# Adaptive-norm transformer block with stick-breaking, forgetting and latent attention plus feed-forward

A Trainium2 kernel in raw Bass, and a series of changes to it. Each change is traced through the code, then its result is given.

The kernel streams 362 weight units of two 128-row tiles through `raw`. ACT's `hi` rounds each unit into `w_hi`, then `lo` on Pool (units below `B_FF`) or the vector engine (the rest) writes the remainder to `w_lo`. `raw` sits on an `ExitStack` that closes before `w_lo` is allocated with the same shape, so `w_lo` lies over it. PE adds high and low products in PSUM and raises `unit_used` at each unit's last matmul. That count gates the refill of `raw` and the reuse of `w_hi`. The modulation tiles stream beside the weights on the sync engine's queue, ordered by `ada_full` and `ada_done`, while attention, output projection and feed-forward follow one another with norms between them.

## The inputs

The reference program's inputs, by name, type and shape:

~~~text
x: float32 [1, 256, 2048]
c: float32 [1, 2048]
w_ada: float32 [1, 2048, 12288]
b_ada: float32 [1, 12288]
norm_mix: float32 [1, 2048]
w_in: float32 [1, 2048, 3912]
q_norm: float32 [1, 512]
w_uq: float32 [1, 512, 1536]
kv_norm: float32 [1, 256]
w_ukv: float32 [1, 256, 2048]
b_forget: float32 [1, 8]
out_norm: float32 [1, 2048]
w_out: float32 [1, 2048, 2048]
norm_ffn: float32 [1, 2048]
w_ff1: float32 [1, 2048, 8192]
w_ff2: float32 [1, 8192, 2048]
final_norm: float32 [2048]
~~~

## The kernel

This version passes the check below. Parts that the changes do not touch are left out, as marked.

~~~python
from contextlib import ExitStack
import numpy as np
import concourse.bass as bass
from concourse import mybir
P = 128
D, S, FF = 2048, 256, 8192
EPS = 1e-6
KT = D // P
H, QL, KVL, NOPE, ROPE, VD = 8, 512, 256, 128, 64, 128
DH = 64
CHUNK, ROPE_BASE = 64, 10000.0
MASKED = -1e30
BW = 512
UK = 2
UC = UK * BW
RING = 6
LOADS = 9
LAG = RING
U_IN = 8 * (KT // UK)
U_UQ, U_UKV = 3 * (QL // P // UK), 4 * (KVL // P // UK)
U_LAT = U_UQ + U_UKV
LAT_ENDS = [1, 3, 5, 6, 7, 8, 9]
U_OUT = (D // BW) * (KT // UK)
HALF = FF // 2 // P
U_FF1 = (FF // 2 // BW) * (KT // UK)
U_FF2 = (D // BW) * (HALF // UK)
B_LAT = U_IN
B_OUT = B_LAT + U_LAT
B_FF = B_OUT + U_OUT
UNITS = B_FF + 2 * (U_FF1 + U_FF2)
ADA = 4
SH_A, SC_A, G_A, SH_M, SC_M, G_M = range(6)
PARTS = (1, 1, 2, 2, 2)
PART_AT = (0, 1, 2, 4, 6, 8)
BLOCKS = 8
V_BLOCKS = (4, 7)
A_GA, A_SHM, A_SCM, A_GM, A_END = 64, 96, 128, 160, 192
A_EARLY = 18
A_X, A_OUT = A_GA + A_EARLY, A_GA + A_EARLY + 48
WIDE = 7
A_WIDE = A_GA - A_GA % WIDE
def ada_of(a):
# ... lines 43 to 49 left out
def ada_part(a):
    return a - A_GA if a < A_X else a - A_X if a < A_OUT else a - A_OUT + A_EARLY
def ada_slot(a):
    return a % WIDE if a < A_WIDE else (a - A_WIDE) % ADA
def ada_round(a):
    return a // WIDE + 1 if a < A_WIDE else A_WIDE // WIDE + (a - A_WIDE) // ADA + 1
def ada_before(a):
    return a - WIDE if a < A_WIDE + ADA else a - ADA
ADA_STOPS = ((8, 9, 10, 12, 14, 16, 17, 18, 19), (19, 21, 23, 25, 27, 29, 31, 32, 32),
             (32, 35, 38, 41, 44, 46, 48, 48, 48), (48, 51, 54, 57, 60, 62, 64, 64, 64),
             (64, 67, 70, 73, 75, 77, 78, 80, 82))
USE_XS = 0
USE_IN = 1
USE_LST = 37
USE_OUT = 42
USE_FFN = 46
USE_FF1A, USE_FF2A, USE_FF1B, USE_FF2B, USE_END = 47, 55, 59, 67, 71
READY_XS, READY_ROT, READY_FFN, READY_END = 1, 2, 3, 4
R_MIX, R_CQ, R_CKV, R_O, R_FFN = 0, 8, 10, 11, 19
C_C, C_B, C_MIX, C_FFN, C_OUT, C_FIN, C_QN, C_KVN, C_BF, C_ONE, C_ID = np.cumsum(
    [0, D // P, 6 * KT, KT, KT, KT, KT, QL // P, KVL // P, 1, P]).tolist()
C_END = C_ID + P
K_ROT, K_COS, K_SIN, K_TRI, K_NEG, K_SEL, K_BF = np.cumsum([0, P, S, S, P, P, H]).tolist()
K_END = K_BF + 4 * P // 2
F32, F32R, BF16 = mybir.dt.float32, mybir.dt.float32r, mybir.dt.bfloat16
ALU, ACT, AX = mybir.AluOpType, mybir.ActivationFunctionType, mybir.AxisListType
SOFT, HEADS = 2 * H, 3 * H
AT_SB, AT_FX, AT_ML = 0, H, 2 * H
LAT_OF = ((0, 1), (2, 3), (4, 5), (6,), (7,), (8,), (9,))
TURN_LAG, WEIGH_LAG = 2, 3
STEPS = H + SOFT + WEIGH_LAG
OUT_BLOCK = (0, 0, 1, 1, 0, 0, 1, 1, 0, 0, 0, 0, 1, 1, 1, 1) + 8 * (2,) + 8 * (3,)
OUT_K = (0, 1, 0, 1, 2, 3, 2, 3, 4, 5, 6, 7, 4, 5, 6, 7) + 2 * tuple(range(8))
OUT_ENDS = (12, 16, 24, 32)
def ada_at(t):
    if t < H:
        return range(A_X + 7 * t // 2, A_X + 7 * (t + 1) // 2)
    at = lambda i: A_X + 28 + 20 * min(15, i) // 15
    return range(at(t - H), at(t - H + 1))
def ada_out(j):
    at = lambda i: A_OUT + (A_GM - A_OUT) * min(25, max(0, i - 4)) // 25
    return range(at(j), at(j + 1))
T_CQ, T_CKV, T_KR, T_F = 0, 4, 6, 7
def hybrid_block(nc, xt_in, cols_in, consts_in, w_ada, weights, out):
    ctx = ExitStack()
    with ctx:
        def sb(name, shape, dt=F32, at=ctx):
            return at.enter_context(nc.sbuf_tensor(name, shape, dt))
        def sem(name):
            return ctx.enter_context(nc.semaphore(name))
        with ExitStack() as r:
            raw = sb("raw", [P, LOADS, UK, BW], F32, r)
        w_lo = sb("w_lo", [P, LOADS, UK, BW], F32R)
        w_hi = sb("w_hi", [P, RING, UK, BW], F32R)
        xT = sb("xT", [P, KT, S])
        ada = sb("ada", [P, ADA, D // 2])
        c_rep = sb("c_rep", [P, D])
        tmp = sb("tmp", [P, 4, S])
        tmp2 = sb("tmp2", [P, 4, S])
        cols = sb("cols", [P, C_END])
        mod = sb("mod", [P, 6, KT])
        c_act = sb("c_act", [P, KT])
        gain = sb("gain", [P, KT])
        plus_one = sb("plus_one", [P, 2 * KT])
        half_sum = sb("half_sum", [P, 2])
        part_sum = sb("part_sum", [P, 6 * KT])
        rstd = sb("rstd", [P, 2, S])
        small = sb("small", [P, KT])
        row = sb("row", [P, 2, HEADS])
        hss = sb("hss", [P, 2, HEADS])
        hy = sb("hy", [P, 2, HEADS])
        ht = sb("ht", [P, 2, HEADS])
        mx = sb("mx", [P, SOFT, 2])
        with ExitStack() as r:
            q_nope = sb("q_nope", [P, H, S], F32, r)
            k_nope = sb("k_nope", [P, H, S], F32, r)
            q_rope = sb("q_rope", [P, H // 2, S], F32, r)
            foxA = sb("foxA", [P, S], F32, r)
# ... lines 128 to 130 left out
        hT = sb("hT", [P, KT, 2, S], F32R)
        with ExitStack() as r:
            pT = sb("pT", [P, 8, S], F32, r)
            with ExitStack() as v:
                qk = sb("qk", [P, 16, S], F32, v)
            oT = sb("oT", [P, 8, 2, S], F32R, r)
            v_sb = sb("v_sb", [P, 2, BW], F32, r)
            v_fx = sb("v_fx", [P, 2, BW], F32, r)
            consts = sb("consts", [P, K_END + 56], F32, r)
            with ExitStack() as v:
                xn = sb("xn", [P, KT, S], F32, v)
            o_tok = sb("o_tok", [P, 2, D], F32, r)
            with ExitStack() as v:
                lat = sb("lat", [P, 6, 2, S], F32R, v)
            with ExitStack() as v:
                ada_more = sb("ada_more", [P, WIDE - ADA, D // 2], F32, v)
                pt = sb("pt", [P, 2, 3 * P], F32, v)
                el = sb("el", [P, 2, 3 * P], F32, v)
                sp = sb("sp", [P, 2, 3 * P], F32, v)
        act = sb("act", [P, HALF, 2, S], F32R)
        ssq = sb("ssq", [P, 4, S])
# ... lines 152 to 160 left out
        def scratch(t):
            return t[:, :, :].rearrange("p a b -> p (a b)")
        probs = [scratch(tmp)[:, i * 384:i * 384 + 384] for i in range(2)]
        ps = [ctx.enter_context(nc.psum_tensor(f"ps{i}", [P, 4, 512], F32)) for i in range(2)]
        ld_cols, ld_const, ld_out = sem("ld_cols"), sem("ld_const"), sem("ld_out")
        ld_x = [sem(f"ld_x{i}") for i in range(4)]
        raw_full = [sem(f"raw_full{i}") for i in range(LOADS)]
        ada_full = [sem(f"ada_full{i}") for i in range(WIDE)]
        hi_done = sem("hi_done")
        lo_pool, lo_vec = sem("lo_pool"), sem("lo_vec")
        unit_used = sem("unit_used")
        psum_ready = sem("psum_ready")
        psum_free = sem("psum_free")
# ... lines 174 to 213 left out
        def split(use):
            if USE_OUT <= use < USE_FFN:
                return (ps[0][:, 2:4, :], ps[1][:, 0:2, :])[(use - USE_OUT) % 2]
            return ps[use % 2][:, 0:2, :]
        def quarters(banks):
            return banks.rearrange("p b (h t) -> p (b h) t", h=2)
        def set_of(use):
            return quarters(split(use))
        latents = ps[0][:, 0:2, :]
        def in_use(p, b):
            return USE_IN + 8 * p + b + (1 if USE_IN + 8 * p + b >= USE_LST else 0)
        def lo_ready(u):
            return (lo_pool, u + 1) if u < B_FF else (lo_vec, u - B_FF + 1)
        crep_ps = [ps[h][:, 2:4, :].rearrange("p b n -> p (b n)") for h in range(2)]
        def part_dest(b):
            if b in V_BLOCKS:
                return v_sb[:, :, :] if b == V_BLOCKS[0] else v_fx[:, :, :]
            if b < 2:
                return pT[:, 4 * b:4 * b + 4, :]
            at = 4 * (b - 2) - (4 if b > V_BLOCKS[0] else 0)
            return qk[:, at:at + 4, :]
        def part_psum(b, use):
            return split(use) if b in V_BLOCKS else set_of(use)
        def ada_in_part(p, b):
            return range(ADA_STOPS[p][b], ADA_STOPS[p][b + 1])
        def ada_room(a):
            slot = ada_slot(a)
            return ada[:, slot, :] if slot < ADA else ada_more[:, slot - ADA, :]
        def scaled(n):
            return n - 16 if n >= R_FFN else n - 8
        def z_bank(i):
            return ps[1][:, i % 3, :]
        def score_bank(j):
            return (ps[1][:, 0, :], ps[1][:, 1, :], ps[0][:, 0, :])[j % 3]
        def out_group(j):
            return j // 4 if j < H else 2 + (j - H) // 2
        def group_bank(g):
            return ps[1][:, 2 + g % 2, :]
        def soft_place(j):
            return AT_FX + j
        def late_bank(pair):
            return ps[0][:, 1, :] if pair < 4 else ps[0][:, pair % 2, :]
        @block.sync
        def _(sp):
            def load_unit(u):
                slot = u % LOADS
                if u >= LOADS:
                    sp.wait_ge(unit_used, u - LOADS + 1)
                sp.dma_start(raw[:, slot, :, :].rearrange("p k n -> p (k n)"),
                             weights[u, :, :]).then_inc(raw_full[slot], 16)
            def load_ada(a):
                if a >= WIDE:
                    sp.wait_ge(ada_done, ada_before(a) + 1)
                sp.dma_start(ada_room(a), w_ada[a, :, :]).then_inc(ada_full[ada_slot(a)], 16)
            sp.dma_start(cols[:, :], cols_in).then_inc(ld_cols, 16)
            load_ada(0)
            for b in range(4):
                sp.dma_start(xT[:, 4 * b:4 * b + 4, :].rearrange("p k t -> p (k t)"),
                             xt_in[:, 4 * b * S:(4 * b + 4) * S]).then_inc(ld_x[b], 16)
            for a in range(1, 7):
                load_ada(a)
            u, ahead = 0, 7
            for _ in range(LOADS - 1):
                load_unit(u)
                u += 1
                if ahead < WIDE + 5:
                    load_ada(ahead)
                    ahead += 1
            for p, n in enumerate(PARTS):
                if p + 2 == len(PARTS):
                    sp.dma_start(consts[:, 0:K_END], consts_in).then_inc(ld_const, 16)
                for b in range(BLOCKS):
                    stop = ada_in_part(p, b).stop
                    room = stop + (WIDE if stop + WIDE <= A_WIDE else ADA) - 1
                    for _ in range(n):
                        if ahead < room:
                            load_ada(ahead)
                            ahead += 1
                        load_unit(u)
                        u += 1
                    while ahead < room:
                        load_ada(ahead)
                        ahead += 1
            for t in range(STEPS):
                while ahead < ada_at(t).stop + ADA:
                    load_ada(ahead)
                    ahead += 1
                for _ in LAT_OF[t] if t < len(LAT_OF) else ():
                    load_unit(u)
                    u += 1
            load_unit(u)
            u += 1
            for j in range(U_OUT):
                load_unit(u)
                u += 1
                while ahead < ada_out(j).stop + ADA:
                    load_ada(ahead)
                    ahead += 1
            for j in range(UNITS - u):
                load_unit(u + j)
                if j % 2 == 1 and A_GM + j // 2 + ADA < A_END:
                    load_ada(A_GM + j // 2 + ADA)
            for j in range(4):
                sp.wait_ge(result_ready, 4 * j + 4)
                src = (tmp, tmp2, sq, ssq)[j]
                sp.dma_start(out[:, 4 * j * S:(4 * j + 4) * S], scratch(src)).then_inc(ld_out, 16)
            sp.wait_ge(ld_out, 64)
        @block.scalar
        def _(sc):
            def hi(u):
                sc.wait_ge(raw_full[u % LOADS], 16 * (u // LOADS + 1))
                if u >= RING:
                    sc.wait_ge(unit_used, u - RING + 1)
                sc.activation(w_hi[:, u % RING, :, :], raw[:, u % LOADS, :, :], ACT.Copy).then_inc(hi_done, 1)
            def square(blocks, it, blk, added):
                sc.wait_ge(x_new, 4 * blocks + 8 * it)
                if added:
                    sc.wait_ge(ssq_done, added)
                sc.activation(sq[:, :, :], xT[:, blk:blk + 4, :], ACT.Square).then_inc(sq_done, 1)
            def square_tiles(blocks, added):
                sc.wait_ge(ssq_done, added)
                for n in range(4):
                    sc.wait_ge(x_new, 4 * blocks - 3 + n)
                    sc.activation(sq[:, n, :], xT[:, KT - 4 + n, :], ACT.Square).then_inc(sq_done, 1)
            def rough(n, halves=1):
                sc.wait_ge(mean_done, n)
                sc.activation(y0[:, 0:halves, :], rstd[:, 0:halves, :], ACT.Ln).then_inc(ln_step, 1)
                sc.wait_ge(ln_step, n)
                sc.activation(y0[:, 0:halves, :], y0[:, 0:halves, :], ACT.Exp, scale=-0.5).then_inc(root_done, 1)
# ... lines 343 to 368 left out
            for b in range(4):
                sc.wait_ge(ld_x[b], 16)
                sc.activation(squares[b][:, :, :], xT[:, 4 * b:4 * b + 4, :], ACT.Square).then_inc(sq_done, 1)
            hi(0)
            rough(1)
            mix_operand(0)
            for u in range(1, RING):
                hi(u)
            u = RING
            for p, n in enumerate(PARTS):
                for b in range(BLOCKS):
                    for _ in range(n):
                        hi(u)
                        u += 1
                    if p == 0:
                        sc.wait_ge(unit_used, b + 1)
                        sc.activation(part_dest(b), part_psum(b, in_use(0, b)), ACT.Copy).then_inc(part_done, 1)
                        sc.wait_ge(part_done, b + 1)
# ... lines 387 to 416 left out
            dests = [q_nope[:, 0:4, :], q_nope[:, 4:8, :], rope_raw[:, :, :], k_nope[:, 0:4, :],
                     k_nope[:, 4:8, :], v_mla[:, :, 0:BW], v_mla[:, :, BW:2 * BW]]
            def read_latent(n):
                sc.wait_ge(unit_used, B_LAT + LAT_OF[n][-1] + 1)
                src = latents if n >= 5 else quarters(latents)
                sc.activation(dests[n], src, ACT.Copy, scale=(NOPE + ROPE) ** -0.5 if n < 3 else 1.0)\
                    .then_inc(latent_read, 1)
# ... lines 424 to 433 left out
            def stick_probs(i):
                sc.wait_ge(sums_done, i + 1)
                if i >= 2:
                    sc.wait_ge(out_ready, i - 1)
                sc.activation(pt[:, i % 2, :], z_bank(i)[:, 0:3 * P], ACT.Exp).then_inc(stick_ready, 1)
# ... lines 439 to 449 left out
            def copy_pt(j):
                sc.wait_ge(probs_turned, j + 1)
                sc.wait_ge(out_ready, H - 1 + j)
                sc.activation(pt[:, j % 2, :], score_bank(j)[:, 0:3 * P], ACT.Copy).then_inc(probs_copied, 1)
            def square_outputs(n):
# ... lines 455 to 459 left out
                c = (H * VD, H * VD + H * DH, 0, H * VD // 2)[n]
                sc.activation(scratch(tmp2).rearrange("p (q c) -> p q c", q=2), o_tok[:, :, c:c + BW],
                              ACT.Square).then_inc(out_squared, 1)
            def head_rough(n, at, count):
                sc.wait_ge(head_step, (1, 5, 9)[n])
                sc.activation(hy[:, :, at:at + count], hss[:, :, at:at + count], ACT.Ln).then_inc(head_ln, 1)
                sc.wait_ge(head_ln, 2 * n + 1)
                sc.activation(hy[:, :, at:at + count], hy[:, :, at:at + count], ACT.Exp, scale=-0.5).then_inc(head_ln, 1)
            def out_hi(pair):
                sc.wait_ge(out_turned, pair + 1)
                for k in range(2):
                    kt = (2 * pair + k + 8) % KT
                    dst = oT[:, kt - 8, 0, :] if pair < 4 else hT[:, kt, 0, :]
                    ins = sc.activation(dst, late_bank(pair)[:, k * S:(k + 1) * S], ACT.Copy,
                                        scale=cols[:, C_OUT + kt:C_OUT + kt + 1])
                ins.then_inc(op_hi, 1)
            for t in range(STEPS):
# ... lines 477 to 480 left out
                if 1 <= t < H:
                    for v in LAT_OF[t - 1]:
                        hi(B_LAT + LAG + v)
                if 1 <= t <= H:
                    stick_probs(t - 1)
# ... lines 486 to 494 left out
                if t == H + 5:
                    head_rough(0, AT_SB, H)
                if t in (H + 10, H + 11):
                    out_hi(t - H - 10)
                if t == H + 12:
                    square_outputs(1)
                if t == H + 14:
                    head_rough(1, AT_FX, H)
                if t == H + 16:
                    square_outputs(2)
                if t == H + 17:
                    hi(B_OUT + LAG + 0)
            out_hi(2)
            hi(B_OUT + LAG + 1)
            out_hi(3)
            hi(B_OUT + LAG + 2)
            square_outputs(3)
            hi(B_OUT + LAG + 3)
            head_rough(2, AT_ML, H)
            sc.wait_ge(c_kept, 2)
            sc.activation(crep_ps[1], c_rep[:, D // 2:D], ACT.Copy).then_inc(c_back, 1)
            for j in range(4, 7):
                hi(B_OUT + LAG + j)
            out_hi(4)
            out_hi(5)
            out_hi(6)
            out_hi(7)
            for j in range(7, U_OUT):
                hi(B_OUT + LAG + j)
                if j in (13, 17, 25):
                    b = (13, 17, 25).index(j)
                    square(b + 1, 0, 4 * b, b)
            square_tiles(4, 3)
            rough(3)
            for j in range(8):
                if j == 0:
                    sc.wait_ge(ada_done, A_GM)
                operand_hi(R_FFN + j, hT[:, 2 * j:2 * j + 2, :, :], mod[:, SH_M, 2 * j:2 * j + 2])
            for half in range(2):
                base = B_FF + half * (U_FF1 + U_FF2)
                use1 = (USE_FF1A, USE_FF1B)[half]
                for it in range(4):
                    for b in range(2):
                        for j in range(8):
                            hi(base + LAG + 16 * it + 8 * b + j)
                        sc.wait_ge(unit_used, base + 8 * b + 8 + 16 * it)
                        sc.wait_ge(squared, 8 * half + b + 2 * it)
                        sc.activation(tmp[:, :, :], set_of(use1 + b + 2 * it), ACT.Relu).then_inc(relu_done, 1)
                        sc.wait_ge(relu2, 8 * half + b + 1 + 2 * it)
                        sc.activation(act[:, 4 * b + 8 * it:4 * b + 8 * it + 4, 0, :], tmp2[:, :, :],
                                      ACT.Copy).then_inc(act_hi, 1)
                def down(it, last=False):
                    for b in range(2):
                        for j in range(16):
                            if not (last and b == 1 and j >= 16 - LAG):
                                hi(base + U_FF1 + LAG + 32 * it + 16 * b + j)
                        if last and b == 1:
                            square_tiles(12, 6)
                        elif half == 1:
                            square(8 + b + 1, it, 4 * b + 8 * it, 3 + b + 2 * it)
                if half == 0:
                    for it in range(2):
                        down(it)
                else:
                    down(0)
                    down(1, last=True)
            rough(4)
        @block.gpsimd
        def _(gp):
            def add_squares(n):
                gp.wait_ge(sq_done, n)
                gp.tensor_tensor(ssq[:, :, :], ssq[:, :, :], sq[:, :, :], ALU.add).then_inc(ssq_done, 1)
            def lo(u):
                slot = u % LOADS
                gp.wait_ge(hi_done, u + 1)
                gp.tensor_tensor(w_lo[:, slot, :, :], raw[:, slot, :, :], w_hi[:, u % RING, :, :].bitcast(F32),
                                 ALU.subtract).then_inc(lo_pool, 1)
            gp.memset(pT[:, 0, :], 1.0).then_inc(warm_ready, 1)
            y, t, r = y0[:, 0, :], tmp2[:, 0, :], rstd[:, 0, :]
            gp.wait_ge(root_done, 1)
            gp.tensor_tensor(t, y, y, ALU.mult).then_inc(first_newton, 1)
            gp.wait_ge(first_newton, 1)
            gp.tensor_tensor(t, t, r, ALU.mult).then_inc(first_newton, 1)
            gp.wait_ge(first_newton, 2)
            gp.tensor_scalar(t, t, -0.5, 1.5, ALU.mult, ALU.add).then_inc(first_newton, 1)
            gp.wait_ge(first_newton, 3)
            gp.tensor_tensor(r, t, y, ALU.mult).then_inc(rstd_ready, 1)
            gp.wait_ge(rstd_ready, 1)
            for k in range(2):
                gp.tensor_tensor(xn[:, 2 * k:2 * k + 2, :], xT[:, 2 * k:2 * k + 2, :],
                                 rstd[:, 0, :].unsqueeze(1).to_broadcast([P, 2, S]), ALU.mult).then_inc(xn_first, 1)
            for u in range(U_IN + 4):
                lo(u)
            gp.wait_ge(unit_used, U_IN)
            gp.memset(foxA[:, :], 0.0).then_inc(fox_filled, 1)
            gp.memset(foxG[:, :], 0.0).then_inc(fox_filled, 1)
            gp.wait_ge(fox_filled, 2)
            gp.memset(foxA[32:32 + H, :], 1.0).then_inc(fox_filled, 1)
            gp.wait_ge(fox_filled, 3)
            gp.memset(foxG[0:H, :], 1.0).then_inc(fox_filled, 1)
            gp.wait_ge(fox_filled, 4)
            def fox_operand(n):
                if n >= 2:
                    gp.wait_ge(scores_done, H + n - 1)
                gp.tensor_scalar(foxB[:, n % 2, :], foxG[:, :], consts[:, K_SEL + n:K_SEL + n + 1], None,
                                 ALU.mult).then_inc(fox_b_ready, 1)
            cos4 = consts[:, K_COS:K_COS + S].unsqueeze(1).to_broadcast([P, 4, S])
            for v in range(4, 10):
                lo(B_LAT + v)
            gp.wait_ge(neg_f_ready, 1)
            fox_operand(0)
            fox_operand(1)
            gp.wait_ge(latent_read, 3)
            gp.tensor_tensor(q_rope[:, :, :], rope_raw[:, :, :], cos4, ALU.mult).then_inc(rope_term, 1)
            for v in range(10, 10 + LAG):
                lo(B_LAT + v)
            gp.wait_ge(rope_turned, 1)
            gp.wait_ge(rope_term, 1)
            gp.tensor_tensor(q_rope[:, :, :], q_rope[:, :, :], tmp2[:, :, :], ALU.add).then_inc(rope_done, 1)
            for n in range(2, H):
                fox_operand(n)
            for n, at in enumerate((AT_SB, AT_FX)):
                gp.wait_ge(head_scaled, n + 1)
                for q in range(2):
                    o = o_tok[:, q, H * VD + n * BW:H * VD + (n + 1) * BW].rearrange("p (h d) -> p h d", d=DH)
                    gp.tensor_tensor(o, o, hss[:, q, at:at + H].unsqueeze(2).to_broadcast([P, H, DH]),
                                     ALU.mult).then_inc(normed, 1)
            for j in range(U_OUT - LAG):
                lo(B_OUT + LAG + j)
                if j == 8:
                    gp.memset(ssq[:, :, :], 0.0).then_inc(zeroed, 1)
                    gp.wait_ge(zeroed, 1)
                if j in (14, 18, 25):
                    add_squares(6 + (14, 18, 25).index(j) + 1)
            gp.wait_ge(rstd_ready, 3)
            gp.memset(ssq[:, :, :], 0.0).then_inc(zeroed, 1)
            gp.wait_ge(zeroed, 2)
            for b in range(3):
                add_squares(13 + b + 1)
        @block.vector
        def _(ve):
            def lo(u):
                slot = u % LOADS
                ve.wait_ge(hi_done, u + 1)
                ve.tensor_tensor(w_lo[:, slot, :, :], raw[:, slot, :, :], w_hi[:, u % RING, :, :].bitcast(F32),
                                 ALU.subtract).then_inc(lo_vec, 1)
            def ada_tile(a):
                room = ada_room(a)
                g, kt, half = ada_of(a)
                if A_GA <= a < A_GM:
                    m = ada_part(a)
                    second = a >= A_OUT or A_X <= a < A_X + A_EARLY
                    part, c = part_sum[:, m:m + 1], crep_ps[half]
                else:
                    second = half == 1
                    part, c = half_sum[:, a % 2:a % 2 + 1], crep_ps[half] if a < A_GA else c_rep[:, half * D // 2:(half + 1) * D // 2]
                bias = cols[:, C_B + KT * g + kt:C_B + KT * g + kt + 1] if g not in (SC_A, SC_M) else \
                    plus_one[:, kt:kt + 1] if g == SC_A else plus_one[:, KT + kt:KT + kt + 1]
                ve.wait_ge(ada_full[ada_slot(a)], 16 * ada_round(a))
                if a >= 2:
                    ve.wait_ge(ada_done, a - 1)
                ve.tensor_tensor_reduce(out=room, in0=room, scale=1.0,
                                        scalar=part if second else bias, in1=c, op0=ALU.mult, op1=ALU.add,
                                        accum_out=mod[:, g, kt:kt + 1] if second else part
                                        ).then_inc(ada_done, 1)
            def mean(use, bank, half, width):
                return ve.tensor_scalar(rstd[:, half, :], ps[use % 2][:, bank, 0:S], 1.0 / width, EPS,
                                        ALU.mult, ALU.add)
            def invert(n, halves=1):
                y, t, r = y0[:, 0:halves, :], tmp2[:, 0:halves, :], rstd[:, 0:halves, :]
# ... lines 665 to 673 left out
            def make_gain(g, c, k0, n, last):
                ve.wait_ge(ada_done, last + 1)
                ve.tensor_tensor(gain[:, k0:k0 + n], mod[:, g, k0:k0 + n], cols[:, c + k0:c + k0 + n],
                                 ALU.mult).then_inc(gain_ready, 1)
            def slot_of(n):
                return tmp[:, 2 * (n % 2):2 * (n % 2) + 2, :]
            def scaled_pair(n, src, g, half):
                if n >= 2:
                    ve.wait_ge(op_lo, n - 1)
                for k in range(2):
                    ins = ve.scalar_tensor_tensor(out=slot_of(n)[:, k, :], in0=src[:, k, :], scalar=g[:, k:k + 1],
                                                  in1=rstd[:, half, :], op0=ALU.mult, op1=ALU.mult)
                ins.then_inc(t_ready, 1)
# ... lines 687 to 697 left out
            def norm_t(r0, j):
                scaled_pair(r0 + j, xT[:, 2 * j:2 * j + 2, :], gain[:, 2 * j:2 * j + 2], 0)
            def norm_lo(r0, shift, j):
                operand_lo(r0 + j, hT[:, 2 * j:2 * j + 2, :, :], mod[:, shift, 2 * j:2 * j + 2])
            def add_block(p, b):
# ... lines 703 to 705 left out
                ve.wait_ge(part_done, 8 if p == 1 else 8 * (p - 1) + b + 1)
                ve.wait_ge(unit_used, 8 * PART_AT[p] + PARTS[p] * (b + 1))
                ve.tensor_tensor(dst, dst, part_psum(b, use), ALU.add).then_inc(part_done, 1)
                ve.wait_ge(part_done, 8 * p + b + 1)
                ve.sem_inc(psum_free, 1)
            def gate_block(use, used, step, blocks, blk, g, it):
                ve.wait_ge(unit_used, used + step * it)
                for n in range(4):
                    x = xT[:, blk + n, :]
# ... lines 715 to 731 left out
            def mix_gain(j):
                ve.wait_ge(ada_done, 8 * j + 8)
                for k in range(2 * j, 2 * j + 2):
                    ins = ve.tensor_scalar(gain[:, k:k + 1], mod[:, SC_A, k:k + 1],
                                           cols[:, C_MIX + k:C_MIX + k + 1], None, ALU.mult)
                ins.then_inc(gain_ready, 1)
            def mix_lo(j):
                ve.wait_ge(op_hi, j + 1)
                ve.tensor_tensor(hT[:, 2 * j:2 * j + 2, 1, :], tmp[:, 2 * (j % 2):2 * (j % 2) + 2, :],
                                 hT[:, 2 * j:2 * j + 2, 0, :].bitcast(F32), ALU.subtract).then_inc(op_lo, 1)
            def latent_means():
# ... lines 743 to 749 left out
                ve.wait_ge(ld_const, 16)
                ve.tensor_tensor(sp[:, 0, 0:S], pT[:, T_KR, :], consts[:, K_COS:K_COS + S], ALU.mult).then_inc(kr_term, 1)
                ve.wait_ge(kr_turned, 1)
                ve.tensor_tensor(sp[:, 1, 0:S], banks[:, 1, 0:S], consts[:, K_SIN:K_SIN + S],
                                 ALU.mult).then_inc(kr_term, 1)
                ve.wait_ge(kr_term, 2)
                ve.sem_inc(psum_free, 1)
                ve.tensor_tensor(pT[:, T_KR, :], sp[:, 0, 0:S], sp[:, 1, 0:S], ALU.add).then_inc(rope_done, 1)
            def normed_tiles(b):
                ve.tensor_tensor(xn[:, 4 * b:4 * b + 4, :], xT[:, 4 * b:4 * b + 4, :],
                                 rstd[:, 0, :].unsqueeze(1).to_broadcast([P, 4, S]), ALU.mult).then_inc(xn_rest, 1)
# ... lines 761 to 823 left out
            def softplus(i):
                ve.wait_ge(ln_done, i + 1)
                if i >= 2:
                    ve.wait_ge(sums_done, i - 1)
                ve.scalar_tensor_tensor(out=sp[:, i % 2, :], in0=z_bank(i)[:, 0:3 * P], scalar=0.0,
                                        in1=el[:, i % 2, :], op0=ALU.max, op1=ALU.add).then_inc(softplus_done, 1)
            def soft_max(j):
                s = score_bank(j)
                ve.wait_ge(scores_done, H + j + 1)
                ve.tensor_reduce(mx[:, j, 0:1], s[:, 0:P], AX.X, ALU.max, negate=True).then_inc(max_done, 1)
                ve.tensor_reduce(mx[:, j, 1:2], s[:, P:3 * P], AX.X, ALU.max, negate=True).then_inc(max_done, 1)
# ... lines 835 to 844 left out
            def sum_outputs(n):
                at, heads = ((AT_SB, 8), (AT_FX, 8), (AT_ML, 4), (AT_ML + 4, 4))[n]
                ve.wait_ge(out_squared, n + 1)
                ve.tensor_reduce(hss[:, :, at:at + heads],
                                 scratch(tmp2).rearrange("p (q h d) -> p q h d", q=2, h=heads), AX.X,
                                 ALU.add).then_inc(out_summed, 1)
            def head_mean(n, at, count, feats):
                h, r, t = hss[:, :, at:at + count], row[:, :, at:at + count], ht[:, :, at:at + count]
                ve.scalar_tensor_tensor(out=t, in0=r, scalar=EPS, in1=r, op0=ALU.mult,
                                        op1=ALU.mult).then_inc(head_step, 1)
                ve.wait_ge(head_step, n)
                return ve.scalar_tensor_tensor(out=h, in0=h, scalar=1.0 / feats, in1=t, op0=ALU.mult, op1=ALU.add)
# ... lines 857 to 934 left out
            def gate_out(b):
                gate_block(USE_OUT + b, B_OUT + OUT_ENDS[b], 0, b, 4 * b, G_A, 0)
            for j in range(U_OUT):
                for a in ada_out(j):
                    ada_tile(a)
                if j >= U_OUT - LAG:
                    lo(B_FF + j - U_OUT + LAG)
                if j in (12, 16, 24):
                    gate_out((12, 16, 24).index(j))
            gate_out(3)
            make_gain(SC_M, C_FFN, 0, KT, A_GM - 1)
# ... lines 946 to 956 left out
            for half in range(2):
                base = B_FF + half * (U_FF1 + U_FF2)
                use1 = (USE_FF1A, USE_FF1B)[half]
                for it in range(8):
                    for j in range(8):
                        lo(base + LAG + 8 * it + j)
                        if half == 0 and j == 1 and it == 0:
                            ve.wait_ge(c_kept, 2)
# ... lines 965 to 981 left out
                def down(it, last=False):
                    for b in range(2):
                        for j in range(16):
                            if not (last and b == 1 and j >= 16 - LAG):
                                lo(base + U_FF1 + LAG + 32 * it + 16 * b + j)
                        gate_block(use2 + b + 2 * it, base + U_FF1 + 16 * b + 16, 32, 4 + 4 * half + b,
                                   4 * b + 8 * it, G_M, it)
                if half == 0:
                    for it in range(2):
                        down(it)
                else:
                    down(0)
                    down(1, last=True)
            ve.wait_ge(psum_ready, READY_END)
            mean(USE_END, 0, 0, D).then_inc(mean_done, 1)
            invert(4)
            for k in range(KT):
                dst = (tmp, tmp2, sq, ssq)[k // 4]
                ve.scalar_tensor_tensor(out=dst[:, k % 4, :], in0=xT[:, k, :], scalar=cols[:, C_FIN + k:C_FIN + k + 1],
                                        in1=rstd[:, 0, :], op0=ALU.mult, op1=ALU.mult).then_inc(result_ready, 1)
        @block.tensor
        def _(pe):
            def take(use):
                if use >= 1:
                    pe.wait_ge(psum_free, use)
            def unit(u, banks, rhs, kt0, ready, first, last):
                slot, low = u % RING, w_lo[:, u % LOADS, :, :]
                acc = quarters(banks)
                pe.wait_ge(*ready)
                pe.wait_ge(hi_done, u + 1)
                for k in range(UK):
                    for n in range(4):
                        w = w_hi[:, slot, k, n * P:(n + 1) * P]
                        for half in range(2):
                            pe.matmul(acc[:, n, :], w, rhs[:, kt0 + k, half, :],
                                      start=first and k == 0 and n % 2 == 0 and half == 0, stop=False,
                                      skip_group_check=True)
                pe.wait_ge(*lo_ready(u))
                for k in range(UK):
                    for n in range(4):
                        ins = pe.matmul(acc[:, n, :], low[:, k, n * P:(n + 1) * P], rhs[:, kt0 + k, 0, :],
                                        start=False, stop=last and k == UK - 1, skip_group_check=True)
                ins.then_inc(unit_used, 1)
            def turned_unit(u, acc, lhs, kt0, ready, first, last):
                slot, low = u % RING, w_lo[:, u % LOADS, :, :]
                pe.wait_ge(*ready)
                pe.wait_ge(hi_done, u + 1)
                for k in range(UK):
                    for t in range(2):
                        for half in range(2):
                            pe.matmul(acc[:, t, :], lhs[:, kt0 + k, half, t * P:(t + 1) * P], w_hi[:, slot, k, :],
                                      start=first and k == 0 and half == 0, stop=False, skip_group_check=True)
                pe.wait_ge(*lo_ready(u))
                for k in range(UK):
                    for t in range(2):
                        ins = pe.matmul(acc[:, t, :], lhs[:, kt0 + k, 0, t * P:(t + 1) * P], low[:, k, :],
                                        start=False, stop=last and k == UK - 1, skip_group_check=True)
                ins.then_inc(unit_used, 1)
            def product(u0, units, use, rhs, kt0, ready, turned=False):
                take(use)
                for j in range(units):
                    (turned_unit if turned else unit)(u0 + j, split(use), rhs, kt0 + UK * j, ready(j), j == 0,
                                                      j == units - 1)
            def residual_sums(use, bank, added, squares):
                s = ps[use % 2][:, bank, 0:S]
                pe.wait_ge(ssq_done, added)
                for k in range(4):
                    pe.matmul(s, ones, ssq[:, k, :], start=(k == 0), stop=False)
                for k in range(4):
                    pe.wait_ge(sq_done, squares + k + 1)
                    ins = pe.matmul(s, ones, sq[:, k, :], start=False, stop=(k == 3))
                ins.then_inc(psum_ready, 1)
            def keep_warm(n):
                for _ in range(n):
                    pe.matmul(ps[1][:, 0, 0:S], pT[:, 0, 0:P], pT[:, 0, :], start=True, stop=True)
# ... lines 1057 to 1093 left out
            def latent(n):
# ... lines 1095 to 1099 left out
                for j, v in enumerate(units):
                    (turned_unit if n >= 5 else unit)(B_LAT + v, latents, lat, (0 if n < 3 else 4) + UK * j,
                                                      (op_lo, R_CQ + j + 1 if n < 3 else R_CKV + 1),
                                                      j == 0, j == len(units) - 1)
            def rotate_queries():
                pe.wait_ge(latent_read, 7)
                for b in range(2):
                    ins = pe.matmul(latents[:, b, :], consts[:, K_ROT:K_ROT + P],
                                    rope_raw[:, 2 * b:2 * b + 2, :], start=True, stop=True)
                ins.then_inc(psum_ready, 1)
# ... lines 1110 to 1124 left out
            def stick_sums(i):
                z, e = z_bank(i), sp[:, i % 2, :]
                triangle, minus = consts[:, K_TRI:K_TRI + P], consts[:, K_NEG:K_NEG + P]
                pe.wait_ge(softplus_done, i + 1)
# ... lines 1129 to 1132 left out
            def weigh(o, p, v, d):
                pe.matmul(o[:, 0:d], p[:, 0:P], v[:, 0, :], start=True, stop=True)
                pe.matmul(o[:, d:2 * d], p[:, P:2 * P], v[:, 0, :], start=True, stop=False)
                return pe.matmul(o[:, d:2 * d], p[:, 2 * P:3 * P], v[:, 1, :], start=False, stop=True)
# ... lines 1137 to 1168 left out
            def turn(j):
                pe.wait_ge(probs_ready, j + 1)
                for b in range(3):
                    ins = pe.transpose(score_bank(j)[:, b * P:(b + 1) * P], probs[j % 2][:, b * P:(b + 1) * P], ident)
                ins.then_inc(probs_turned, 1)
# ... lines 1174 to 1197 left out
            def out_unit(j):
# ... lines 1199 to 1203 left out
                if j == 2:
                    pe.wait_ge(probs_copied, SOFT)
                unit(B_OUT + j, split(USE_OUT + b), oT if k < 4 else hT, 2 * (k % 4), (op_lo, R_O + k + 1),
                     k == 0, k == 7)
            for t in range(STEPS):
# ... lines 1209 to 1230 left out
                if t in (H + 17, H + 18):
                    out_turn(t - H - 15)
            for j in range(2, U_OUT):
                if j in (7, 8):
                    out_turn(2 * j - 10)
# ... lines 1236 to 1248 left out
def feature_columns(v):
    return np.asarray(v).reshape(-1, P).T
def shape_constants():
    c = np.zeros((P, K_END), np.float32)
    m = np.arange(P)
    low = m % ROPE < ROPE // 2
    c[m[low] + ROPE // 2, K_ROT + m[low]] = -1.0
    c[m[~low] - ROPE // 2, K_ROT + m[~low]] = 1.0
    inv = np.float32(ROPE_BASE) ** (-np.arange(0, ROPE, 2, dtype=np.float32) / np.float32(ROPE))
    ang = np.arange(S, dtype=np.float32)[None, :] * inv[m % (ROPE // 2)][:, None]
# ... lines 1259 to 1270 left out
def units_of(w):
    k, n = w.shape
    return w.reshape(k // (UK * P), UK, P, n // BW, BW).transpose(3, 0, 2, 1, 4).reshape(-1, P, UC)
def kernel(x, c, w_ada, b_ada, norm_mix, w_in, q_norm, w_uq, kv_norm, w_ukv, b_forget,
           out_norm, w_out, norm_ffn, w_ff1, w_ff2, final_norm):
    import concourse.bacc as bacc
    from concourse.bass_utils import run_bass_kernel_spmd
    f32 = np.float32
# ... lines 1279 to 1285 left out
    ukv = w_ukv.reshape(KVL, H, NOPE + VD)
    parts = [w_in[UK * P * at:UK * P * (at + n)] for at, n in zip(PART_AT, PARTS)]
    parts += [
        uq[:, :, :NOPE].reshape(QL, -1), uq[:, :, NOPE:].reshape(QL, -1),
# ... lines 1290 to 1311 left out
    aps = [nc.dram_tensor(f"in_{n}", v.shape, F32, kind="ExternalInput").ap() for n, v in arrays.items()]
    y = nc.dram_tensor("y", (P, KT * S), F32, kind="ExternalOutput").ap()
# ... lines 1314 to 1318 left out
~~~

## The check

Each version is built for the chip and then run in the instruction-level simulator with its race detector on. The run must end, and the outputs must be finite and agree with the reference within bounds. A version can fail by a data race (a PSUM bank conflict among them), a semaphore race, a deadlock, NaN or inf, wrong values, a read of memory that it has not written, or a refusal by the build. The simulator fills memory that was never written with NaN and refuses most reads of bytes that still belong to an earlier tile.

## Change 1, to the kernel above

~~~diff
--- before.py
+++ after.py
@@ -13,8 +13,8 @@
 BW = 512
 UK = 2
 UC = UK * BW
-RING = 6
-LOADS = 9
+RING = 4
+LOADS = 7
 LAG = RING
 U_IN = 8 * (KT // UK)
 U_UQ, U_UKV = 3 * (QL // P // UK), 4 * (KVL // P // UK)
@@ -97,9 +97,8 @@
             return at.enter_context(nc.sbuf_tensor(name, shape, dt))
         def sem(name):
             return ctx.enter_context(nc.semaphore(name))
-        with ExitStack() as r:
-            raw = sb("raw", [P, LOADS, UK, BW], F32, r)
-        w_lo = sb("w_lo", [P, LOADS, UK, BW], F32R)
+        raw = sb("raw", [P, LOADS, UK, BW])
+        w_lo = sb("w_lo", [P, RING, UK, BW], F32R)
         w_hi = sb("w_hi", [P, RING, UK, BW], F32R)
         xT = sb("xT", [P, KT, S])
         ada = sb("ada", [P, ADA, D // 2])
@@ -258,7 +257,7 @@
             def load_unit(u):
                 slot = u % LOADS
                 if u >= LOADS:
-                    sp.wait_ge(unit_used, u - LOADS + 1)
+                    sp.wait_ge(*lo_ready(u - LOADS))
                 sp.dma_start(raw[:, slot, :, :].rearrange("p k n -> p (k n)"),
                              weights[u, :, :]).then_inc(raw_full[slot], 16)
             def load_ada(a):
@@ -565,9 +564,9 @@
                 gp.wait_ge(sq_done, n)
                 gp.tensor_tensor(ssq[:, :, :], ssq[:, :, :], sq[:, :, :], ALU.add).then_inc(ssq_done, 1)
             def lo(u):
-                slot = u % LOADS
+                slot = u % RING
                 gp.wait_ge(hi_done, u + 1)
-                gp.tensor_tensor(w_lo[:, slot, :, :], raw[:, slot, :, :], w_hi[:, u % RING, :, :].bitcast(F32),
+                gp.tensor_tensor(w_lo[:, slot, :, :], raw[:, u % LOADS, :, :], w_hi[:, slot, :, :].bitcast(F32),
                                  ALU.subtract).then_inc(lo_pool, 1)
             gp.memset(pT[:, 0, :], 1.0).then_inc(warm_ready, 1)
             y, t, r = y0[:, 0, :], tmp2[:, 0, :], rstd[:, 0, :]
@@ -624,8 +623,8 @@
                 if j == 8:
                     gp.memset(ssq[:, :, :], 0.0).then_inc(zeroed, 1)
                     gp.wait_ge(zeroed, 1)
-                if j in (14, 18, 25):
-                    add_squares(6 + (14, 18, 25).index(j) + 1)
+                if j in (14, 18, 26):
+                    add_squares(6 + (14, 18, 26).index(j) + 1)
             gp.wait_ge(rstd_ready, 3)
             gp.memset(ssq[:, :, :], 0.0).then_inc(zeroed, 1)
             gp.wait_ge(zeroed, 2)
@@ -634,9 +633,9 @@
         @block.vector
         def _(ve):
             def lo(u):
-                slot = u % LOADS
+                slot = u % RING
                 ve.wait_ge(hi_done, u + 1)
-                ve.tensor_tensor(w_lo[:, slot, :, :], raw[:, slot, :, :], w_hi[:, u % RING, :, :].bitcast(F32),
+                ve.tensor_tensor(w_lo[:, slot, :, :], raw[:, u % LOADS, :, :], w_hi[:, slot, :, :].bitcast(F32),
                                  ALU.subtract).then_inc(lo_vec, 1)
             def ada_tile(a):
                 room = ada_room(a)
@@ -1005,7 +1004,7 @@
                 if use >= 1:
                     pe.wait_ge(psum_free, use)
             def unit(u, banks, rhs, kt0, ready, first, last):
-                slot, low = u % RING, w_lo[:, u % LOADS, :, :]
+                slot, low = u % RING, w_lo[:, u % RING, :, :]
                 acc = quarters(banks)
                 pe.wait_ge(*ready)
                 pe.wait_ge(hi_done, u + 1)
@@ -1023,7 +1022,7 @@
                                         start=False, stop=last and k == UK - 1, skip_group_check=True)
                 ins.then_inc(unit_used, 1)
             def turned_unit(u, acc, lhs, kt0, ready, first, last):
-                slot, low = u % RING, w_lo[:, u % LOADS, :, :]
+                slot, low = u % RING, w_lo[:, u % RING, :, :]
                 pe.wait_ge(*ready)
                 pe.wait_ge(hi_done, u + 1)
                 for k in range(UK):
~~~

The change gives `raw` and `w_lo` separate storage, with `LOADS` at 7 and `RING` at 4, makes `load_unit` wait on `lo_ready(u - LOADS)`, and moves the third `add_squares` to `j == 26`. Two things are to be checked: whether that wait covers every read of the `raw` slot being refilled, and whether the `hi_done` wait in `lo` keeps `w_lo` slots unwritten until their matmuls finish.

`load_unit(u)` refills slot `u % 7` of `raw`, which unit `u - 7` filled. That slot has two readers: `hi`, which raises `hi_done`, and `lo`, which raises `lo_pool` or `lo_vec` and starts only after `hi_done` reaches its unit plus one. PE reads `w_lo`, now separate storage. `lo_ready(u - LOADS)` picks the counter of the engine that ran that `lo`: Pool raises `lo_pool` 68 + 6 + 4 + 28 = 106 times, once per unit below `B_FF`, and `lo_vec` counts from there. The wait covers both reads.

`lo(u)` overwrites the slot that unit `u - 4` read. `hi(u)` waits for `unit_used` at `u - RING + 1`, raised by that unit's last low matmul, and the Trainium skill's page "TensorE: Matmul & The Clock Gate" states that matmuls complete in program order. So `hi_done` at `u + 1` follows those reads.

The three buffers take 28 + 16 + 16 = 60 KiB per partition, equal to the earlier 36 + 24. `range(U_OUT - LAG)` is `range(28)`, which contains 26. Each later loop of loads starts two units earlier and looks back two units less, so a load waits for the `lo` of the unit whose matmuls the load at its place awaited before.

Verdict: it passes the check.

Result: the version passed the check.

## Change 2, to the kernel above

~~~diff
--- before.py
+++ after.py
@@ -624,8 +624,8 @@
                 if j == 8:
                     gp.memset(ssq[:, :, :], 0.0).then_inc(zeroed, 1)
                     gp.wait_ge(zeroed, 1)
-                if j in (14, 18, 25):
-                    add_squares(6 + (14, 18, 25).index(j) + 1)
+                if j in (14, 18, 26):
+                    add_squares(6 + (14, 18, 26).index(j) + 1)
             gp.wait_ge(rstd_ready, 3)
             gp.memset(ssq[:, :, :], 0.0).then_inc(zeroed, 1)
             gp.wait_ge(zeroed, 2)
~~~

The change moves the third of the `add_squares` calls in the gpsimd loop over output units from `j == 25` to `j == 26`. Two things are to be checked: whether `range(U_OUT - LAG)` contains all three listed values of `j`, and whether `ssq_done` reaches every count that `square`, `square_tiles` and `residual_sums` wait for.

`LAG` equals `RING`, 6, and `U_OUT` is 32, so Pool's loop is `range(26)` and its last `j` is 25. The values 14 and 18 are met and 26 is not. Each `add_squares` raises `ssq_done` by one, so the loop leaves it at 2.

The calls `square(b + 1, 0, 4 * b, b)` ask for at most 2 and go through. `square_tiles(4, 3)` asks for 3, so ACT stops there, ahead of `rough(3)`. PE's `residual_sums` for the feed-forward norm needs `ssq_done` and then the `sq_done` counts that `square_tiles` would raise, so `psum_ready` does not reach `READY_FFN`, 3. Without that sum the vector engine cannot form the third `rstd`, and `rstd_ready` stays below 3.

Pool, past its loop, waits at `gp.wait_ge(rstd_ready, 3)`, and its remaining three `add_squares` calls stand below that line. Pool waits for the vector engine, the vector engine for PE, and PE for Pool's missing third addition: a deadlock.

Verdict: it deadlocks.

Result: the version deadlocked.

~~~text
DeadlockException: Deadlock detected!
simulate(): machine quiescent with 39 timeline(s) still parked — deadlock:
  Core 0: PL waits for DVE, DVE waits for PE, PE waits for PL.
  Core 0: PL is stuck at I-3036 (Memset, kernel.py:630): rstd_ready (Sem145) is 2 and must be >= 
~~~

## Change 3, on top of change 1

~~~diff
--- before.py
+++ after.py
@@ -257,7 +257,7 @@
             def load_unit(u):
                 slot = u % LOADS
                 if u >= LOADS:
-                    sp.wait_ge(*lo_ready(u - LOADS))
+                    sp.wait_ge(unit_used, u - LOADS + 1)
                 sp.dma_start(raw[:, slot, :, :].rearrange("p k n -> p (k n)"),
                              weights[u, :, :]).then_inc(raw_full[slot], 16)
             def load_ada(a):
~~~

The change makes `load_unit` wait for `unit_used` to reach `u - LOADS + 1`, where it waited on `lo_ready(u - LOADS)`. Two things are to be checked: whether that `unit_used` count implies that both `hi` and `lo` have finished reading the `raw` slot, and whether each unit waited for can complete without a weight or `ada` load queued later on the sync engine.

The low matmuls in `unit` and `turned_unit` wait on `lo_ready(u)`, and the last of them raises `unit_used`. `lo(u)` itself starts after `hi_done` reaches `u + 1`. When `unit_used` reaches `u - LOADS + 1`, unit `u - 7` has passed `hi`, `lo` and its matmuls, so both readers of its `raw` slot have finished.

The unit waited for lies seven loads back, so its weights are already queued. In the `PARTS` loop the `ada` loads run to `room`, 6 or 3 tiles past each block's `stop`. Units 0 to 69 are issued by then, so the `STEPS` loop issues 70 to 79 and waits for units 63 to 72, all below `B_OUT`, 74. At `t` = 6, `load_unit(79)` waits for latent unit 72 with tiles through 106 + 4 - 1 = 109 queued, which includes all of step 7's. The single load waits for unit 73 and the first `U_OUT` load for unit 74, with tiles through 133 queued; the steps' tiles end at 129. These waits need nothing queued behind them, and the loads after them stand among the `ada` loads as in the kernel above, where load u + 2 waits for the same unit, u - 7.

Verdict: it passes the check.

Result: the version passed the check.

## Change 4, to the kernel above

~~~diff
--- before.py
+++ after.py
@@ -634,9 +634,9 @@
         @block.vector
         def _(ve):
             def lo(u):
-                slot = u % LOADS
+                full = raw[:, u % LOADS, :, :]
                 ve.wait_ge(hi_done, u + 1)
-                ve.tensor_tensor(w_lo[:, slot, :, :], raw[:, slot, :, :], w_hi[:, u % RING, :, :].bitcast(F32),
+                ve.tensor_tensor(full.bitcast(F32R), full, w_hi[:, u % RING, :, :].bitcast(F32),
                                  ALU.subtract).then_inc(lo_vec, 1)
             def ada_tile(a):
                 room = ada_room(a)
~~~

The change makes the vector engine's `lo` write its difference through an `F32R` bitcast of the `raw` slot instead of through `w_lo`. Two things are to be checked: whether `raw[:, u % LOADS, :, :]` and `w_lo[:, u % LOADS, :, :]` occupy the same bytes, and whether the build and the matmuls reading `w_lo` accept values written through the bitcast as they do values written through `w_lo`.

`raw` and `w_lo` both have shape `[P, LOADS, UK, BW]` with 4-byte elements, 36864 bytes per partition. `raw` is entered on the stack `r`, which closes before `w_lo` is allocated, so `w_lo` takes over its place and slot `u % LOADS` of each is the same bytes.

The sync engine's DMA fills a slot through `raw`. The line `ve.tensor_tensor(w_lo[:, slot, :, :], ...)` was what handed the slot to `w_lo` for units from `B_FF`, 106, on; Pool's `lo` still does so for the units below. With the output `full.bitcast(F32R)` the write goes through `raw` again, since a bitcast changes the type and not the tensor. In `unit`, PE reads `low`, which is `w_lo[:, u % LOADS, :, :]`. For unit 106, slot 7, those bytes were last written through `raw` by both the load and `lo`, so they still belong to the earlier tensor and the simulator refuses the read.

Only the simulator's ownership rule is broken: on a chip the same F32R differences would lie at the same addresses, ordered by `lo_vec`.

Verdict: it reads memory that it has not written, or goes out of bounds.

Result: the version read memory that it had not written, or went out of bounds.

~~~text
RuntimeError: Attempt to read data for sbuf tensor w_lo (id: 7) accessed memory that's potentially conflicting with
  - raw (line 97, 
~~~

## Change 5, to the kernel above

~~~diff
--- before.py
+++ after.py
@@ -13,8 +13,8 @@
 BW = 512
 UK = 2
 UC = UK * BW
-RING = 6
-LOADS = 9
+RING = 4
+LOADS = 7
 LAG = RING
 U_IN = 8 * (KT // UK)
 U_UQ, U_UKV = 3 * (QL // P // UK), 4 * (KVL // P // UK)
@@ -301,8 +301,6 @@
                 for _ in LAT_OF[t] if t < len(LAT_OF) else ():
                     load_unit(u)
                     u += 1
-            load_unit(u)
-            u += 1
             for j in range(U_OUT):
                 load_unit(u)
                 u += 1
@@ -517,9 +515,10 @@
                 hi(B_OUT + LAG + j)
             out_hi(4)
             out_hi(5)
+            hi(B_OUT + LAG + 7)
             out_hi(6)
             out_hi(7)
-            for j in range(7, U_OUT):
+            for j in range(8, U_OUT):
                 hi(B_OUT + LAG + j)
                 if j in (13, 17, 25):
                     b = (13, 17, 25).index(j)
@@ -624,8 +623,8 @@
                 if j == 8:
                     gp.memset(ssq[:, :, :], 0.0).then_inc(zeroed, 1)
                     gp.wait_ge(zeroed, 1)
-                if j in (14, 18, 25):
-                    add_squares(6 + (14, 18, 25).index(j) + 1)
+                if j in (14, 18, 26):
+                    add_squares(6 + (14, 18, 26).index(j) + 1)
             gp.wait_ge(rstd_ready, 3)
             gp.memset(ssq[:, :, :], 0.0).then_inc(zeroed, 1)
             gp.wait_ge(zeroed, 2)
~~~

The change sets `RING` to 4 and `LOADS` to 7, drops the single `load_unit` before the sync engine's `U_OUT` loop, issues `hi(B_OUT + LAG + 7)` before `out_hi(6)`, and moves the third `add_squares` to `j == 26`. Two things are to be checked: whether `range(U_OUT - LAG)` contains 26, and whether that `hi`'s unit is loaded without an `ada_done` count that depends on `out_hi(6)`.

`LAG` is now 4, so Pool's loop is `range(28)` and 26 lies inside it; the third `add_squares` is issued.

`hi(B_OUT + LAG + 7)` is `hi(85)`: slot 85 % 7 = 1, waiting for `raw_full[1]` at 16 × 13 = 208. Units 0 to 79 are loaded through `STEPS`, so the `U_OUT` loop issues unit 80 + `j`, and unit 85 comes at `j` = 5. `STEPS` leaves `ahead` at 134. At `j` = 4, `ada_out(4).stop` is 131, so `load_ada(134)` stands before `load_unit(85)` and waits for `ada_done` at 131, that is, for tile 130.

The vector engine takes tile 130 at `j` = 4 of its own `U_OUT` loop. That loop splits no output operands, yet its `gate_out` at `j` = 12 waits for units reading all eight pairs, so the low halves stand before it. Pair 6's low half needs `op_hi` at `R_O` + 7 = 18, and `out_hi(6)` is behind `hi(85)`. ACT waits for sync, sync for the vector engine, and the vector engine for ACT.

Verdict: it deadlocks.

Result: the version deadlocked.

~~~text
DeadlockException: Deadlock detected!
simulate(): machine quiescent with 12 timeline(s) still parked — deadlock:
  Core 0: ACT waits for SP, SP waits for DVE, DVE waits for ACT.
  Core 0: ACT is stuck at I-1789 (EventSemaphore, just before kernel.py:325): raw_full1 (Sem108) is 192 and must be >= 208. SP I-485 (DMACopy, kernel.py:262) would add 16, but comes 1 instruction after I-483, where SP is stuck; 39 more instructions would add to it.
  Core 0: SP is stuck at I-483 (DMACopy, kernel.py:267): ada_done (Sem127) is 130 and must be >= 131. DVE I-15151 (ISA, kernel.py:655) would add 1, but comes 6 instructions after I-3863, where DVE is stuck; 61 more instructions would add to it.
[cut]
~~~
